# A change to a kernel

A Trainium2 kernel in Tile. Each change is traced through the code before it is run; then its result is given, and at the end why.

## The inputs

From the reference program:

~~~python
D_MODEL = 1024
BATCH = 1
SEQ = 256
DEPTH = 2
N_A_LAYERS = DEPTH // 2
N_B_LAYERS = DEPTH - N_A_LAYERS
DN_ALPHA = (2.0 * DEPTH) ** 0.25
DN_BETA = (8.0 * DEPTH) ** -0.25
LN_EPS = 1e-5
HEAD_NORM_EPS = 1e-6
MIX_WIDTH = D_MODEL
MEM_LEN = 256
MEM_HEADS = 4
MEM_HEAD_DIM = D_MODEL // 16
MEM_WIDTH = MEM_HEADS * MEM_HEAD_DIM
GLA_HEADS = 4
GLA_DV = (MIX_WIDTH - MEM_WIDTH) // GLA_HEADS
GLA_DK = GLA_DV // 2
GLA_GATE_RANK = 16
GLA_TAU = 16.0
GLA_CHUNK = 64
GLA_QK_WIDTH = GLA_HEADS * GLA_DK
GLA_V_WIDTH = GLA_HEADS * GLA_DV
DIL_PAIRS = ((128, 1), (512, 4), (2048, 16))
DIL_GROUPS = len(DIL_PAIRS)
DIL_SLOTS = 6
DIL_HEAD_DIM = (MIX_WIDTH - MEM_WIDTH) // DIL_SLOTS
DIL_BLOCK = 128
DIL_Q_WIDTH = DIL_GROUPS * DIL_SLOTS * DIL_HEAD_DIM
DIL_KV_WIDTH = DIL_SLOTS * DIL_HEAD_DIM
PEER_N_KEYS = 128
PEER_EXPERTS = PEER_N_KEYS * PEER_N_KEYS
PEER_HEADS = 8
PEER_TOPK = 16
PEER_QDIM = 256
PEER_HALF = PEER_QDIM // 2
PEER_TOKEN_BLOCK = 128
A_IN_WIDTH = A_M1
def setup_inputs(seed=0):
    out = dict(first_inputs(seed))
    for name, value in second_inputs(seed + 1).items():
        if name != "x":
            out[name + "_2"] = value
    return out
def setup_inputs(seed=0):
    import zlib
    import numpy as np
    out = dict(_drawn_inputs(seed))
    spreads = {}
    factors = {'a_b_gate': 6.52,
     'a_norm_g': 4.709,
     'nsa_cmp_pos_k_2': 24.504,
     'nsa_cmp_pos_v_2': 24.417,
     'nsa_cmp_w1_k_2': 3.265,
     'nsa_cmp_w2_k_2': 3.28,
     'moe_b_grp_2': 25.906,
     'moe_b_rt_2': 20.159}
    for name, (base, spread) in spreads.items():
        noise = np.random.default_rng([zlib.crc32(name.encode()), seed]).standard_normal(out[name].shape)
        drawn = base * np.exp(spread * noise) if base else spread * noise
        out[name] = jnp.asarray(drawn.astype(out[name].dtype))
    for name, factor in factors.items():
        out[name] = (out[name] * factor).astype(out[name].dtype)
    return out
~~~

## The kernel

This version passes the check below. Parts that the changes do not touch are left out, as marked.

~~~python
import math
from contextlib import ExitStack
import numpy as np
import concourse.bass as bass
import concourse.tile as tile
from concourse import mybir
F32 = mybir.dt.float32
F32R = mybir.dt.float32r
BF16 = mybir.dt.bfloat16
I32 = mybir.dt.int32
U32 = mybir.dt.uint32
AF = mybir.ActivationFunctionType
ALU = mybir.AluOpType
AX = mybir.AxisListType
D = 1024
S = 256
ALPHA = math.sqrt(2.0)
LN_EPS = 1e-5
HEAD_EPS = 1e-6
NEG = -1.0e30
RAW_N = 2048
PIECE_N = 1024
def panels(widths):
    out = []
    for c, w in enumerate(widths):
        kk = min(8, PIECE_N // w)
        k = 0
        while k < 8:
            n = min(kk, 8 - k)
            out.append((c, k, n, w))
            k += n
    return out
def load_units(sizes):
    out, cur, tot = [], [], 0
    for i, n in enumerate(sizes):
        if tot + n > RAW_N:
            out.append(cur)
            cur, tot = [], 0
        cur.append(i)
        tot += n
    out.append(cur)
    return out
# ... lines 43 to 55 left out
GLA_W = {"q": [96] * 4, "k": [96] * 4, "v": [512, 256], "r": [512, 256], "m": [128] * 2}
B_Q = [128] * 18
B_M = [128] * 2
KV_K = [128] * 6
KV_V = [512, 256]
PQ_W = [128] * 16
AB_W = [512, 512, 280, 512, 512, 512]
SB_QK = [128] * 16
SB_V = [512, 512]
RT_W = [20]
# ... lines 66 to 110 left out
CONST_OFF, CONST = const_table()
CONST_EARLY = CONST_OFF["sel"][0]
# ... lines 113 to 175 left out
class Net:
    def __init__(self, nc, tc, a, out, ctx):
# ... lines 178 to 180 left out
        self.const = e(tc.tile_pool(name="const", bufs=1))
        self.state = e(tc.tile_pool(name="state", bufs=1))
        self.sraw = e(tc.tile_pool(name="sraw", bufs=3))
        self.shl = e(tc.tile_pool(name="shl", bufs=4))
        self.w4 = e(tc.tile_pool(name="w4", bufs=4))
        self.sm = e(tc.tile_pool(name="sm", bufs=4))
        self.ps_mm = e(tc.tile_pool(name="ps_mm", bufs=4, space=bass.MemoryType.PSUM))
        self.ps_acc = e(tc.tile_pool(name="ps_acc", bufs=4, space=bass.MemoryType.PSUM))
        self.dram = e(tc.tile_pool(name="dram", bufs=1, space=bass.MemoryType.DRAM))
    def t(self, pool, shape, dt, tag, **k):
        self.n += 1
        return pool.tile(shape, dt, name=f"{tag}_{self.n}", tag=tag, **k)
    def mm(self):
        return self.t(self.ps_mm, [128, 512], F32, "mm")
    def acc(self):
        return self.t(self.ps_acc, [128, 512], F32, "acc")
    def small(self, n, tag, dt=F32, shape=None):
        return self.t(self.sm, shape or [128, n], dt, tag)
    def constants(self):
        nc = self.nc
        n = CONST_EARLY
        c = self.t(self.const, [128, n], F32, "c")
        nc.sync.dma_start(c, self.a["c"][:, 0:n])
        def col(k):
            o, w = CONST_OFF[k]
            return c[:, o : o + w]
        self.ident, self.iota = col("ident"), col("iota")
        self.tri, self.up, self.ntril = col("tri"), col("up"), col("ntril")
        self.identb = self.t(self.const, [128, 128], BF16, "identb")
        nc.vector.tensor_copy(self.identb, self.ident)
        self.causal = self.t(self.const, [128, 128], BF16, "causal")
        nc.vector.tensor_copy(self.causal, col("causal"))
        self.strict = self.t(self.const, [128, 128], BF16, "strict")
        nc.vector.tensor_copy(self.strict, col("strict"))
        self.trim = self.t(self.const, [128, 128], I32, "trim")
        nc.vector.tensor_scalar(self.trim, self.tri, 0.0, None, op0=ALU.is_gt)
        self.bias = {}
        for v in (LN_EPS, HEAD_EPS, 1.0):
            b = self.t(self.const, [128, 1], F32, "bias%d" % len(self.bias))
            nc.vector.memset(b, v)
            self.bias[v] = b
    def load_const(self, pool, key, dt=F32):
        o, w = CONST_OFF[key]
        r = self.t(pool, [128, w], F32, "cl_" + key)
        self.nc.sync.dma_start(r, self.a["c"][:, o : o + w])
        if dt == F32:
            return r
        b = self.t(pool, [128, w], dt, "clb_" + key)
        self.nc.vector.tensor_copy(b, r)
        return b
    def split_to(self, hi, lo, src):
        self.nc.scalar.copy(hi, src)
        self.nc.vector.tensor_tensor(lo, src, hi.bitcast(F32), op=ALU.subtract)
    def split(self, src, n):
        hi = self.t(self.shl, [128, PIECE_N], F32R, "hi")
        lo = self.t(self.shl, [128, PIECE_N], F32R, "lo")
        self.split_to(hi[:, :n], lo[:, :n], src)
        return hi, lo
    def raw(self):
        return self.t(self.sraw, [128, RAW_N], F32, "raw")
    def packed(self, name, widths):
        ps = panels(widths)
        off = 0
        for u in load_units([n * w for _, _, n, w in ps]):
            tot = sum(ps[i][2] * ps[i][3] for i in u)
            raw = self.raw()
            self.nc.sync.dma_start(
                raw[:, :tot], self.a[name][off : off + 128 * tot].rearrange("(p n) -> p n", p=128)
            )
            off += 128 * tot
            o = 0
            for i in u:
                c, k0, n, w = ps[i]
                hi, lo = self.split(raw[:, o : o + n * w], n * w)
                o += n * w
                for k in range(n):
                    yield c, k0 + k, hi[:, k * w : (k + 1) * w], lo[:, k * w : (k + 1) * w]
    def three(self, ps, l, r, start, stop, **k):
        mm = self.nc.tensor.matmul
        mm(ps, l[0], r[0], start=start, stop=False, **k)
        mm(ps, l[0], r[1], start=False, stop=False, **k)
        mm(ps, l[1], r[0], start=False, stop=stop, **k)
    def proj_tw(self, xT, name, widths, sink, first=False, between=None):
        late = []
        for c, k, hi, lo in self.packed(name, widths):
            if k == 0:
                ps = [self.mm(), self.mm()]
            w = widths[c]
            for t in range(2):
                args = (ps[t][:, :w], [z[:, k, t * 128 : (t + 1) * 128] for z in xT], (hi, lo), k == 0, k == 7)
                if t and first and c == 0:
                    late.append(args)
                else:
                    self.three(*args)
            if between and not late:
                between()
            if k == 7:
                while late:
                    self.three(*late.pop(0))
                sink(c, ps)
    def proj_wt(self, xT, name, widths, sink):
        for c, k, hi, lo in self.packed(name, widths):
            if k == 0:
                ps = self.mm()
            w = widths[c]
            self.three(ps[:w, :S], (hi, lo), [z[:, k, :] for z in xT], k == 0, k == 7)
            if k == 7:
                sink(c, ps)
    def hl(self, pool, n, tag):
        return [self.t(pool, [128, n, S], F32R, f"{tag}_{i}") for i in "hl"]
# ... lines 291 to 303 left out
    def residual_ln(self, x, y, idx, after):
        nc = self.nc
        gb = []
        for j in range(2):
            p = self.t(self.w4, [128, D], F32, "w4")
            nc.scalar.dma_start(p, self.a["ln"][idx[0] + j, idx[1] : idx[1] + 1, :].to_broadcast([128, D]))
            gb.append(p)
        for t in range(2):
            pre = self.t(self.w4, [128, D], F32, "w4")
            st = self.small(12, "st", shape=[128, 2, 6])
            for h in range(2):
                sl = slice(h * 512, (h + 1) * 512)
                nc.vector.scalar_tensor_tensor(
                    pre[:, sl], x[:, t, sl], ALPHA, y[t][h], op0=ALU.mult, op1=ALU.add
                )
                nc.vector.bn_stats(st[:, h], pre[:, sl])
            mv = self.small(2, "mv")
            nc.vector.bn_aggr(mv, st)
            sd = self.small(1, "sd")
            nc.scalar.activation(sd, mv[:, 1:2], AF.Sqrt, bias=self.bias[LN_EPS])
            nc.vector.scalar_tensor_tensor(pre, pre, mv[:, 0:1], gb[0], op0=ALU.subtract, op1=ALU.mult)
            rs = self.small(1, "rs")
            nc.vector.reciprocal(rs, sd)
            nc.vector.scalar_tensor_tensor(x[:, t, :], pre, rs, gb[1], op0=ALU.mult, op1=ALU.add)
            after(t)
    def rows(self, ap, r0):
        raw = self.raw()
        self.nc.sync.dma_start(
            raw.rearrange("p (j d) -> p j d", j=2), ap[r0 : r0 + 256].rearrange("(j p) d -> p j d", p=128)
        )
        for j in range(2):
            yield self.split(raw[:, j * D : (j + 1) * D], D)
    def row_mm(self, out, lt, w, first, last):
        for h in range(2):
            self.three(out[h], lt, [z[:, h * 512 : (h + 1) * 512] for z in w], first, last)
    def out_ln(self, x, cT, name, idx, pairs, after, between=None):
        bank = self.mm if between else self.acc
        y = [[bank(), bank()] for _ in range(2)]
        lhs = lambda k, t: [z[:, k, t * 128 : (t + 1) * 128] for z in cT]
        late = []
        for i, p in enumerate(pairs):
            for j, w in enumerate(self.rows(self.a[name], p * 256)):
                k, n = 2 * p + j, 2 * i + j
                self.row_mm(y[0], lhs(k, 0), w, n == 0, n == 7)
                late.append((k, n, w))
                if n < 4:
                    self.row_mm(y[1], lhs(k, 1), w, n == 0, n == 7)
                    late.pop()
                    if between:
                        between()
        for k, n, w in late:
            self.row_mm(y[1], lhs(k, 1), w, n == 0, n == 7)
        self.residual_ln(x, y, idx, after)
    def mem_kv(self, pool, l):
        km = self.t(pool, [128, 2, S], F32, "km")
        vm = self.t(pool, [128, 2, 256], F32, "vm")
        with self.tc.tile_pool(name=f"memT{l}", bufs=1) as p:
            mT = self.hl(p, 8, "memT")
            self.load_T("memT", mT)
            self.proj_wt(mT, f"mem_k{l}", [128, 128], lambda c, ps: self.nc.scalar.copy(km[:, c, :], ps[:, :S]))
            def sv(c, ps):
                for t in range(2):
                    self.nc.scalar.copy(vm[:, t, :], ps[t][:, :256])
            self.proj_tw(mT, f"mem_v{l}", [256], sv)
        return km, vm
    def load_T(self, name, hl, split=True):
        res = []
        for k in range(0, 8, 4):
            raw = self.raw()
            r = raw[:, : 4 * S].rearrange("p (k t) -> p k t", k=4)
            self.nc.sync.dma_start(r, self.a[name][:, k : k + 4, :])
            res.append(r)
            if split:
                self.split_to(hl[0][:, k : k + 4], hl[1][:, k : k + 4], r)
        return res
    def mem_attn(self, pool, l, qmT, cT):
        nc = self.nc
        kmT, vm = self.kv
        sc = 64 ** -0.5
        Ps = {}
        for half in range(2):
            r = slice(half * 64, half * 64 + 64)
            for t in range(2):
                tt = slice(t * 128, t * 128 + 128)
                ps = self.mm()
                for p in range(2):
                    nc.tensor.matmul(ps[:, p * S : (p + 1) * S], qmT[r, p, tt], kmT[r, p, :], start=True, stop=True)
                p3 = ps.rearrange("q (p m) -> q p m", p=2)
                mx = self.small(2, "mmx")
                nc.vector.tensor_reduce(mx, p3, axis=AX.X, op=ALU.max)
                nm = self.small(2, "mnm")
                nc.vector.tensor_scalar(nm, mx, -sc, None, op0=ALU.mult)
                P = self.t(self.w4, [128, 2, S], F32, "w4")
# ... lines 397 to 405 left out
                Ps[half, t] = P
        yield
        for half in range(2):
            r = slice(half * 64, half * 64 + 64)
            PT = self.t(pool, [128, 2, 2, S], F32, "memPT", bufs=1)
            for t in range(2):
                P = Ps[half, t]
# ... lines 413 to 429 left out
    def gla(self, xT, cT, ctx):
        nc = self.nc
        hg = self.hg
        pool = ctx.enter_context(self.tc.tile_pool(name="gla", bufs=1))
# ... lines 434 to 474 left out
        def sq(c, ps):
            nc.vector.scalar_tensor_tensor(qt[:, c], ps[:96, :S], sc, ebT[:, c], op0=ALU.mult, op1=ALU.mult)
        def sk(c, ps):
            nc.scalar.copy(kr[:, c], ps[:96, :S])
            nc.vector.tensor_tensor(kt[:, c], ps[:96, :S], nbT[:, c], op=ALU.mult)
# ... lines 480 to 482 left out
        def sgv(c, ps):
            for t in range(2):
                nc.scalar.copy(v[:, t, c * 512 : c * 512 + GLA_W["v"][c]], ps[t][:, : GLA_W["v"][c]])
# ... lines 486 to 492 left out
        for t in range(2):
# ... lines 494 to 497 left out
            A = pl([128, 4, 128], f"at{t}")
# ... lines 499 to 561 left out
        ma = self.mem_attn(pool, 0, qmT, cT)
        next(ma)
        def sr(c, ps):
            if c == 0:
                next(ma, None)
            w = GLA_W["r"][c]
            for t in range(2):
                r = pl([128, 512], "r", bufs=2)
                nc.scalar.activation(r[:, :w], ps[t][:, :w], AF.Silu)
                sl = slice(c * 512, c * 512 + w)
                nc.vector.tensor_tensor(mix[:, t, sl], mix[:, t, sl], r[:, :w], op=ALU.mult)
                self.to_T(mix, cT, k0=4 * c, n=w // 128, ts=(t,), src0=4 * c)
        self.proj_tw(xT, "gla_r", GLA_W["r"], sr)
    def dilated(self, xT, cT, ctx):
        nc = self.nc
        pool = ctx.enter_context(self.tc.tile_pool(name="dil", bufs=1))
# ... lines 578 to 584 left out
        def sv(c, ps):
            for t in range(2):
                nc.scalar.copy(v[:, t, c * 512 : c * 512 + KV_V[c]], ps[t][:, : KV_V[c]])
# ... lines 588 to 590 left out
        ma = self.mem_attn(pool, 1, qmT, cT)
        next(ma)
        sc = 128 ** -0.5
        def attend(s):
            res = []
            for t in range(2):
# ... lines 597 to 620 left out
                P = self.t(self.w4, [128, 3, 256], F32, "w4")
# ... lines 622 to 639 left out
        def combine(s, Pn):
            PT = pl([128, 3, 128], "PT", bufs=2)
# ... lines 642 to 654 left out
        def sq(c, ps):
            s, g = divmod(c, 3)
            nc.scalar.copy(qT[:, g * 6 + s], ps[:, :S])
            if c == 1:
                next(ma, None)
            if g == 2:
                pend.append((s, attend(s)))
                if len(pend) > 1:
                    combine(*pend.pop(0))
        self.proj_wt(xT, "b_q", B_Q, sq)
        combine(*pend.pop(0))
    def peer(self, l, x, xT, idx, ctx, after, R=10, SP=14):
        nc = self.nc
        pool = ctx.enter_context(self.tc.tile_pool(name=f"peer{l}", bufs=1))
# ... lines 669 to 675 left out
        def top16(src, n, best, where):
            nc.vector.max(best[:, 0:8], src)
            nc.vector.max_index(where[:, 0:8], best[:, 0:8], src)
            rep = self.small(128, "rep", shape=[128, 128])[:, :n]
            nc.vector.match_replace(rep, best[:, 0:8], src, -3.0e38)
            nc.vector.max(best[:, 8:16], rep)
            nc.vector.max_index(where[:, 8:16], best[:, 8:16], rep)
        def sq(hp, ps):
            q = pl([128, S], "q", bufs=3)
            nc.scalar.copy(q, ps[:, :S])
            s = self.acc()
            for t in range(2):
                nc.tensor.matmul(
                    s[:, t * 128 : (t + 1) * 128], q[:, t * 128 : (t + 1) * 128], sk[:, hp % 2, :], start=True, stop=True
                )
            for t in range(2):
                top16(s[:, t * 128 : (t + 1) * 128], 128, top[:, t, hp], tix[:, t, hp])
        gh = {}
        def first_H():
# ... lines 695 to 708 left out
            return g
        def hidden_w(c, between=lambda: None):
            for kh in range(2):
                raw = self.raw()
                nc.sync.dma_start(raw, self.a[f"peer_u{l}"][c, kh].rearrange("p k e -> p (k e)"))
                for i in range(2):
                    w = self.split(raw[:, i * 1024 : (i + 1) * 1024], 1024)
                    for k2 in range(2):
                        yield kh * 4 + i * 2 + k2, [z[:, k2 * 512 : (k2 + 1) * 512] for z in w]
                    between()
        def keep(c, src, f):
            g = pl([128, 4, S], "gs", bufs=2) if c < SP else pl([128, 4, S], "gh", bufs=R)
            for i in range(2):
                f(g[:, 2 * i : 2 * i + 2], src[i].rearrange("p (b t) -> p b t", b=2))
            if c < SP:
                nc.scalar.dma_start(Hd[c], g.rearrange("p b t -> p (b t)"))
            else:
                gh[c] = g
        def turn(g):
            ps = [self.mm(), self.mm()]
            for b in range(4):
                for t in range(2):
                    o = b % 2 * S + t * 128
                    nc.tensor.transpose(ps[b // 2][:, o : o + 128], g[:, t, b * 128 : (b + 1) * 128], self.ident)
            keep(0, ps, nc.scalar.copy)
        def H(c, between=lambda: None):
            ps = [self.mm(), self.mm()]
            for k, w in hidden_w(c, between):
                for b in range(4):
                    self.three(
                        ps[b // 2][:, b % 2 * S : (b % 2 + 1) * S], [z[:, b * 128 : (b + 1) * 128] for z in w],
                        [z[:, k] for z in xT], k == 0 and b % 2 == 0, k == 7, skip_group_check=True,
                    )
            keep(c, ps, lambda o, i: nc.scalar.activation(o, i, AF.Gelu))
        def back(c):
            gh[c] = pl([128, 4, S], "gh", bufs=R)
            nc.sync.dma_start(gh[c].rearrange("p b t -> p (b t)"), Hd[c])
# ... lines 746 to 749 left out
        def choose():
            for t in range(2):
                yield from pick(t)
            for t in range(2):
                yield from build_G(t)
        def pick(t):
            tv = top[:, t].rearrange("p (h a) i -> p h a i", a=2)
# ... lines 757 to 766 left out
            pos = pl([128, 8, 16], "pos", U32)
            yield 2.0
            for h in range(8):
                top16(cand[:, h], 72, best[:, h], pos[:, h])
                yield 2.0
            pf = pos.rearrange("p h k -> p (h k)")
            sh = pl([128, 3, 128], "sh", U32)
# ... lines 774 to 786 left out
            nc.vector.tensor_tensor(jb, pf, tmp, op=ALU.subtract)
            yield 2.0
            e = pl([128, 8, 16], "e")
            nc.vector.tensor_tensor(e, best, best[:, :, 0:1].to_broadcast([128, 8, 16]), op=ALU.subtract)
# ... lines 791 to 796 left out
            nc.vector.tensor_copy(tixf, tix[:, t])
            yield 2.0
            iab = work[:, :256].rearrange("p (a k) -> p a k", a=2)
            for a in range(2):
                for hh in range(2):
# ... lines 802 to 812 left out
                    nc.vector.tensor_reduce(iab[:, a, hh * 64 : (hh + 1) * 64], oh, axis=AX.X, op=ALU.add)
                    yield 2.0
            tt = slice(t * 128, (t + 1) * 128)
            ps = self.acc()
# ... lines 817 to 820 left out
            for i in (1, 2):
                nc.vector.tensor_scalar(slots[i + 2][:, tt], slots[i][:, tt], -1.0, None, op0=ALU.mult)
            yield 2.0
        iaT, ibT, gT, nibT, ngT = slots
        def build_G(t):
            for t0 in range(t * 128, (t + 1) * 128, 16):
                stage = pl([128, 128, 16], "at", bufs=2)
                for q in range(4):
# ... lines 829 to 848 left out
                    nc.scalar.copy(stage[:, :, 4 * q : 4 * q + 4], ps.rearrange("p (t a) -> p a t", t=4))
                    yield 1.2
                nc.scalar.dma_start(Gd[t0 // 16], stage.rearrange("p a t -> p (a t)"))
        at = {}
        G2 = []
        def prep(c):
            if c % 2 == 0:
                G2.append(pl([128, 16, 128], "G", bufs=2))
                nc.sync.dma_start(G2[-1], Gd[:, :, c * 64 : (c + 2) * 64].rearrange("k p f -> p k f"))
            G = G2[-1][:, :, c % 2 * 64 : (c % 2 + 1) * 64]
            g = gh.pop(c)
            g4 = g.rearrange("p a (k t) -> p a k t", k=16)
            nc.vector.tensor_tensor(g4, g4, G.rearrange("p k (a t) -> p a k t", a=4), op=ALU.mult)
            at[c] = pl([128, 2, 4, S], "at", F32R, bufs=2)
            self.split_to(at[c][:, 0], at[c][:, 1], g)
        out = []
        order = list(range(SP, 32)) + list(range(SP))
        def V(c):
            a = at.pop(c)
            if not out:
                out.extend([self.acc(), self.acc()] for _ in range(2))
            late = []
            for i in range(2):
                for j, w in enumerate(self.rows(self.a[f"peer_v{l}"], c * 512 + i * 256)):
                    b = i * 2 + j
                    for t in range(2):
                        args = (out[t], [a[:, z, b, t * 128 : (t + 1) * 128] for z in range(2)], w,
                                c == order[0] and b == 0, c == order[-1] and b == 3)
                        if t and c == order[-1]:
                            late.append(args)
                        else:
# ... lines 880 to 886 left out
        def drive():
            done[1] += step
            while done[0] < done[1]:
                u = next(gen, None)
                if u is None:
                    break
                done[0] += u
        for c in range(1, n1):
            H(c, drive)
        for _ in gen:
# ... lines 897 to 906 left out
    def scores(self, qT, kT, rows, gate):
        nc = self.nc
        sc = 64 ** -0.5
        res = []
        for t in range(2):
            tt = slice(t * 128, (t + 1) * 128)
            nk = 128 * (t + 1)
            per = 4 // (t + 1)
            P = self.t(self.w4, [128, 4, 256], F32, "w4")
            mx, nm, z, rz = [self.small(4, n) for n in ("cmx", "cnm", "cz", "crz")]
            banks = []
            for b in range(t + 1):
                ps = self.mm()
                p3 = ps.rearrange("q (j k) -> q j k", j=per)
                for i in range(per):
                    j = b * per + i
                    nc.tensor.matmul(p3[:, i], qT(j)[rows, tt], kT(j)[rows, :nk], start=i == 0, stop=False,
                                     skip_group_check=True)
                nc.tensor.matmul(
                    p3[:, :, nk - 128 : nk], self.identb, self.causal[:, None, :].to_broadcast([128, per, 128]),
                    start=False, stop=True, skip_group_check=True,
                )
                nc.vector.tensor_reduce(mx[:, b * per : (b + 1) * per], p3, axis=AX.X, op=ALU.max)
                banks.append(p3)
            nc.vector.tensor_scalar(nm, mx, -sc, None, op0=ALU.mult)
            for j in range(4):
                nc.scalar.activation(
                    P[:, j, :nk], banks[j // per][:, j % per], AF.Exp, bias=nm[:, j : j + 1], scale=sc,
                    accum_out=z[:, j : j + 1],
                )
            nc.vector.reciprocal(rz, z)
            if gate is not None:
                nc.vector.tensor_tensor(rz, rz, gate[t], op=ALU.mult)
            nc.vector.tensor_tensor(
                P[:, :, :nk], P[:, :, :nk], rz[:, :, None].to_broadcast([128, 4, nk]), op=ALU.mult
            )
            res.append(P)
        return res
    def turn(self, Ps, out):
        for t in range(2):
            for k in range(t + 1):
                pt = self.acc()
                for j in range(4):
                    self.nc.tensor.transpose(
                        pt[:, j * 128 : (j + 1) * 128], Ps[t][:, j, k * 128 : (k + 1) * 128], self.ident
                    )
                self.nc.scalar.copy(out[:, :, t + k, :], pt.rearrange("q (j t) -> q j t", j=4))
    def even(self, xT, cT, ctx):
        nc = self.nc
        pool = ctx.enter_context(self.tc.tile_pool(name="even", bufs=1))
# ... lines 957 to 984 left out
            r = pl([128, 2, 32], "r" + n)
            nc.vector.tensor_scalar(kk, ang, 1.0 / tau, quarter, op0=ALU.mult, op1=ALU.add)
            nc.vector.tensor_scalar(kk, kk, big, None, op0=ALU.add)
            nc.vector.tensor_scalar(kk, kk, big, None, op0=ALU.subtract)
            nc.vector.scalar_tensor_tensor(r, kk, -c1, ang, op0=ALU.mult, op1=ALU.add)
            nc.vector.scalar_tensor_tensor(r, kk, -c2, r, op0=ALU.mult, op1=ALU.add)
            nc.vector.scalar_tensor_tensor(r, kk, -c3, r, op0=ALU.mult, op1=ALU.add)
            pi32 = 3.1415925
            nc.vector.tensor_scalar(r, r, quarter * tau, pi32, op0=ALU.add, op1=ALU.min)
            nc.vector.tensor_scalar(r, r, -pi32, None, op0=ALU.max)
            nc.scalar.activation(r, r, AF.Sin)
            trig[n] = r
        nsin = pl([128, 2, 32], "nsin")
        nc.vector.tensor_scalar(nsin, trig["sin"], -1.0, None, op0=ALU.mult)
        def rope(ps, t, nh):
            n = nh * 64
            o = pl([128, 512], "rope", bufs=2)
            u = pl([128, 512], "ropeu", bufs=2)
            p4 = ps[:, :n].rearrange("p (h a d) -> p h a d", a=2, d=32)
            u4 = u[:, :n].rearrange("p (h a d) -> p h a d", a=2, d=32)
            nc.vector.tensor_tensor(
                o[:, :n].rearrange("p (h d) -> p h d", d=32), ps[:, :n].rearrange("p (h d) -> p h d", d=32),
                trig["cos"][:, t : t + 1, :].to_broadcast([128, 2 * nh, 32]), op=ALU.mult,
            )
            for a, sn in ((0, nsin), (1, trig["sin"])):
                nc.vector.tensor_tensor(
                    u4[:, :, a], p4[:, :, 1 - a], sn[:, t : t + 1, :].to_broadcast([128, nh, 32]), op=ALU.mult
                )
            nc.vector.tensor_tensor(o[:, :n], o[:, :n], u[:, :n], op=ALU.add)
            return o
        qaT, qmT, kmT = [pl([128, 4, S], n) for n in ("qaT", "qmT", "kmT")]
        kswT = pl([128, 2, S], "kswT")
        kvc = pl([128, 2, 2, 128], "kvc")
        vs = pl([128, 2, 2, 128], "vs")
        vm = pl([128, 2, 512], "vm")
        gate = pl([128, 2, 24], "gate")
        def to_pairs(o, dst, t, n, off=0):
            ps = self.acc()
            for j in range(n):
                nc.tensor.transpose(ps[:, j * 128 : (j + 1) * 128], o[:, off + j * 128 : off + (j + 1) * 128], self.ident)
            nc.scalar.copy(dst[:, :n, t * 128 : (t + 1) * 128], ps[:, : n * 128].rearrange("p (j t) -> p j t", j=n))
        jobs = []
        def go():
            while jobs:
                try:
                    return next(jobs[0])
                except StopIteration:
                    jobs.pop(0)
        def sink(c, ps):
            for t in range(2):
                if c in (1, 3, 4):
                    to_pairs(rope(ps[t], t, 8), {1: qaT, 3: qmT, 4: kmT}[c], t, 4)
                elif c == 0:
                    o = rope(ps[t], t, 6)
                    nc.vector.tensor_copy(kvc[:, 0, t], o[:, 0:128])
                    to_pairs(o, kswT, t, 2, off=128)
                    nc.scalar.copy(kvc[:, 1, t], ps[t][:, 384:512])
                elif c == 2:
                    nc.scalar.copy(vs[:, 0, t], ps[t][:, 0:128])
                    nc.scalar.copy(vs[:, 1, t], ps[t][:, 128:256])
                    nc.scalar.activation(gate[:, t], ps[t][:, 256:280], AF.Sigmoid)
                else:
                    nc.scalar.copy(vm[:, t], ps[t])
            if c in work:
                jobs.append(work[c]())
        kcT = pl([128, 15], "kcT")
        vc = pl([15, 128], "vc")
        def compress():
            kps, hs = [], []
            for i in range(2):
                ps = self.acc()
                for h in range(2):
                    for t in range(2):
                        for par in range(2):
                            nc.tensor.matmul(
                                ps[par * 64 : par * 64 + 64, h * 128 + t * 64 : h * 128 + t * 64 + 64],
                                kvc[:, i, t, h * 64 : (h + 1) * 64], sel[:, par * 64 : par * 64 + 64],
                                start=True, stop=True,
                            )
                kp = pl([128, 2, 128], "kp", bufs=2)
                nc.vector.tensor_copy(kp, ps[:, :256].rearrange("p (h u) -> p h u", h=2))
                kps.append(kp)
                yield
            for i, n in enumerate("kv"):
                k4 = kps[i].rearrange("p h (n s) -> p s h n", s=8)
                kx = pl([128, 2, 8, 2, 15], "kx", bufs=2)
                for g in range(2):
                    nc.vector.tensor_tensor(
                        kx[:, g], k4[:, :, :, g : g + 15],
                        cpos[:, i * 16 + g * 8 : i * 16 + g * 8 + 8][:, :, None, None].to_broadcast([128, 8, 2, 15]),
                        op=ALU.add,
                    )
                kf = kx.rearrange("p g s h n -> p (g s) (h n)")
                p1 = self.acc()
                for c in range(16):
                    nc.tensor.matmul(p1[:, :30], w1[n][:, c], kf[:, c], start=c == 0, stop=c == 15)
                h1 = pl([128, 30], "h1", bufs=2)
                nc.scalar.activation(h1, p1[:, :30], AF.Gelu_apprx_tanh)
                hs.append(h1)
                yield
            for i, n in enumerate("kv"):
                p3 = self.acc()
                for h in range(2):
                    hh = hs[i][:, h * 15 : (h + 1) * 15]
                    if n == "k":
                        nc.tensor.matmul(p3[h * 64 : h * 64 + 64, 0:15], w2[:, 0:64], hh, start=True, stop=True)
                    else:
                        nc.tensor.matmul(p3[0:15, h * 64 : (h + 1) * 64], hh, w2[:, 64:128], start=True, stop=True)
                if n == "k":
                    nc.vector.tensor_copy(kcT, p3[:, 0:15])
                else:
                    nc.vector.tensor_copy(vc, p3[0:15, 0:128])
            yield
        mm = lambda o, l, r, st, sp: nc.tensor.matmul(o, l, r, start=st, stop=sp, skip_group_check=True)
        def moba():
            Ps = []
            for h in range(2):
                Ps.append(
                    self.scores(lambda j: qmT[:, j], lambda j: kmT[:, j], slice(h * 64, h * 64 + 64), None)
                )
                for _ in range(4):
                    yield
            oms = []
            for half in range(2):
                om = pl([128, 4, 3, 128], "PT", bufs=3)
                self.turn(Ps[half], om)
                oms.append(om)
                yield
            for half in range(2):
                rows = slice(half * 64, half * 64 + 64)
                for pp in range(2):
                    ps = self.acc()
                    for i in range(2):
                        j = 2 * pp + i
                        a, b = i * S, i * S + 128
                        hs = slice((2 * j + half) * 64, (2 * j + half) * 64 + 64)
                        mm(ps[rows, a : a + S], vm[:, 0, hs], oms[half][:, j, 0:2, :], True, False)
                        mm(ps[rows, b : b + 128], vm[:, 1, hs], oms[half][:, j, 2, :], False, True)
                    k0 = 4 + 2 * pp
                    self.split_to(
                        cT[0][rows, k0 : k0 + 2, :], cT[1][rows, k0 : k0 + 2, :],
                        ps[rows].rearrange("q (j t) -> q j t", j=2),
                    )
                yield
        g4 = gate.rearrange("p t (h b) -> p t h b", b=3)
        sc = 64 ** -0.5
        def compressed(half):
            rows = slice(half * 64, half * 64 + 64)
            PC = pl([15, 4, S], "PC", bufs=2)
            es = []
            for t in range(2):
                tt = slice(t * 128, (t + 1) * 128)
                ps = self.acc()
                p3 = ps[:, :60].rearrange("q (j n) -> q j n", j=4)
                for j in range(4):
                    nc.tensor.matmul(p3[:, j], qaT[rows, j, tt], kcT[rows, :], start=j == 0, stop=False,
                                     skip_group_check=True)
                nc.tensor.matmul(
                    p3, self.identb, cadd[:, None, t * 15 : (t + 1) * 15].to_broadcast([128, 4, 15]),
                    start=False, stop=True, skip_group_check=True,
                )
                mx = self.small(4, "xmx")
                nc.vector.tensor_reduce(mx, p3, axis=AX.X, op=ALU.max)
                e = pl([128, 4, 15], "ce", bufs=4)
                nc.vector.tensor_tensor(e, p3, mx[:, :, None].to_broadcast([128, 4, 15]), op=ALU.subtract)
                nc.scalar.activation(e, e, AF.Exp, scale=sc)
                nc.vector.tensor_tensor(
                    e, e, cone[:, None, t * 15 : (t + 1) * 15].to_broadcast([128, 4, 15]), op=ALU.mult
                )
                z = self.small(4, "xz")
                nc.vector.tensor_reduce(z, e, axis=AX.X, op=ALU.add)
                nc.vector.tensor_scalar(z, z, 1e-30, None, op0=ALU.max)
                nc.vector.reciprocal(z, z)
                nc.vector.tensor_tensor(z, z, g4[:, t, half * 4 : half * 4 + 4, 0], op=ALU.mult)
                nc.vector.tensor_tensor(e, e, z[:, :, None].to_broadcast([128, 4, 15]), op=ALU.mult)
                es.append(e)
            def turn():
                for t, e in enumerate(es):
                    pt = self.acc()
                    for j in range(4):
                        nc.tensor.transpose(pt[0:15, j * 128 : (j + 1) * 128], e[:, j], self.ident)
                    nc.scalar.copy(
                        PC[:, :, t * 128 : (t + 1) * 128], pt[0:15, :].rearrange("q (j t) -> q j t", j=4)
                    )
                return PC
            return turn
        def unit(half, b):
            return self.scores(
                lambda j: qaT[:, j], lambda j: kswT[:, b], slice(half * 64, half * 64 + 64),
                [g4[:, t, half * 4 : half * 4 + 4, 1 + b] for t in range(2)],
            )
        def turned(Ps):
            o = pl([128, 4, 3, 128], "PT", bufs=3)
            self.turn(Ps, o)
            return o
        def nsa():
            order = [(h, b) for h in range(2) for b in range(2)]
            ahead = {order[0]: unit(*order[0])}
            yield
            for n, (half, b) in enumerate(order):
                if b == 0:
                    pc = compressed(half)
                    PT = []
                    yield
                if n + 1 < 4:
                    ahead[order[n + 1]] = unit(*order[n + 1])
                    yield
                PT.append(turned(ahead.pop((half, b))))
                yield
                if b == 0:
                    PC = pc()
                    yield
                    continue
                rows = slice(half * 64, half * 64 + 64)
                for pp in range(2):
                    ps = self.acc()
                    for i in range(2):
                        j = 2 * pp + i
                        a, c = i * S, i * S + 128
                        mm(ps[rows, a : a + S], vc[:, rows], PC[:, j], True, False)
                        for x in range(2):
                            mm(ps[rows, a : a + S], vs[:, x, 0, rows], PT[x][:, j, 0:2, :], False, False)
                            mm(ps[rows, c : c + 128], vs[:, x, 1, rows], PT[x][:, j, 2, :], False, x == 1)
                    self.split_to(
                        cT[0][rows, 2 * pp : 2 * pp + 2, :], cT[1][rows, 2 * pp : 2 * pp + 2, :],
                        ps[rows].rearrange("q (j t) -> q j t", j=2),
                    )
                    yield
        work = {0: compress, 2: nsa, 4: moba}
        self.proj_tw(xT, "ab_in", AB_W, sink, first=True, between=go)
        return go
    def stick(self, xT, cT, ctx):
        nc = self.nc
        pool = ctx.enter_context(self.tc.tile_pool(name="stick", bufs=1))
        pl = lambda shape, tag, dt=F32, **k: self.t(pool, shape, dt, tag, **k)
        none = pl([128, 128], "none")
        nc.vector.memset(none, -1.0)
        qT, kT = pl([128, 8, S], "qT"), pl([128, 8, S], "kT")
        v = pl([128, 2, D], "v")
        gens = []
        def go():
            if gens and next(gens[0], True):
                gens.pop(0)
        def sqk(c, ps):
            p = c // 2
            if c % 2 == 0:
                nc.scalar.mul(qT[:, p], ps[:, :S], 0.125)
            else:
                nc.scalar.copy(kT[:, p], ps[:, :S])
            go()
            if c % 4 == 3:
                gens.append(batch(p - 1))
                go()
        def sv(c, ps):
            for t in range(2):
                nc.scalar.copy(v[:, t, c * 512 : (c + 1) * 512], ps[t])
        mm = lambda o, l, r, st, sp: nc.tensor.matmul(o, l, r, start=st, stop=sp, skip_group_check=True)
        heads = [(p, half) for p in range(2) for half in range(2)]
        def batch(p0):
            zs = []
            n = S + 128
            L = pl([128, 4, n], "L", bufs=2)
            for i, (dp, half) in enumerate(heads):
                rows = slice(half * 64, half * 64 + 64)
                z = self.acc()
                p = p0 + dp
                B = z[:, S:n]
                mm(z[:, :S], kT[rows, p, 0:128], qT[rows, p, :], True, False)
                mm(B, kT[rows, p, 128:256], qT[rows, p, 128:256], False, False)
                mm(z[:, 0:128], self.identb, self.strict, False, False)
                mm(B, self.identb, self.strict, False, True)
                nc.scalar.activation(L[:, i], z[:, :n], AF.Abs)
                zs.append(z)
            nc.scalar.activation(L, L, AF.Exp, scale=-1.0)
            nc.scalar.activation(L, L, AF.Ln, bias=self.bias[1.0])
            for i, z in enumerate(zs):
                nc.vector.scalar_tensor_tensor(L[:, i], z[:, :n], 0.0, L[:, i], op0=ALU.max, op1=ALU.add)
            yield
            yield
            yield
            for i, z in enumerate(zs):
                mm(z[:, :S], self.ntril, L[:, i, :S], False, False)
                mm(z[:, 128:256], none, L[:, i, S:], False, False)
                mm(z[:, S:n], self.ntril, L[:, i, S:], False, True)
                nc.scalar.activation(L[:, i], z[:, :n], AF.Exp)
            yield
            o = self.mm() if p0 < 6 else self.acc()
            for i, (dp, half) in enumerate(heads):
                rows = slice(half * 64, half * 64 + 64)
                p, c0 = p0 + dp, dp * S
                hs = slice((2 * p + half) * 64, (2 * p + half) * 64 + 64)
                mm(o[rows, c0 : c0 + S], v[:, 0, hs], L[:, i, :S], True, False)
                mm(o[rows, c0 + 128 : c0 + 256], v[:, 1, hs], L[:, i, S:], False, True)
            self.split_to(
                cT[0][:, p0 : p0 + 2, :], cT[1][:, p0 : p0 + 2, :], o.rearrange("p (j t) -> p j t", j=2)
            )
            yield True
        self.proj_tw(xT, "sb_v", SB_V, sv, first=True)
        self.proj_wt(xT, "sb_qk", SB_QK, sqk)
        return go
    def first_max(self, pool, src, desc, n):
        TT, RD = self.nc.vector.tensor_tensor, self.nc.vector.tensor_reduce
        B4 = [128, 2, 4]
        m, r = [self.t(pool, [128, 2], F32, k + n) for k in "mr"]
        oh = self.t(pool, B4, F32, "oh" + n)
        d4 = desc[:, None, :].to_broadcast(B4)
        RD(m, src, axis=AX.X, op=ALU.max)
        TT(oh, src, m[:, :, None].to_broadcast(B4), op=ALU.is_equal)
        TT(oh, oh, d4, op=ALU.mult)
        RD(r, oh, axis=AX.X, op=ALU.max)
        TT(oh, d4, r[:, :, None].to_broadcast(B4), op=ALU.is_equal)
        return m, oh
    def route(self, pool, l, xT):
        nc = self.nc
        pl = lambda shape, tag, dt=F32, **k: self.t(pool, shape, dt, tag, **k)
        rb = pl([128, 20], "rb")
        nc.scalar.dma_start(rb, self.a[f"rt_b{l}"].to_broadcast([128, 20]))
        lg = pl([128, 2, 20], "lg")
        def sink(c, ps):
            for t in range(2):
                nc.vector.tensor_tensor(lg[:, t], ps[t][:, :20], rb, op=ALU.add)
        self.proj_tw(xT, f"rt_w{l}", RT_W, sink, first=True)
        TT, TS, RD = nc.vector.tensor_tensor, nc.vector.tensor_scalar, nc.vector.tensor_reduce
        B4 = [128, 2, 4]
        bc = lambda ap: ap[:, :, None].to_broadcast(B4)
        desc = pl([128, 4], "desc")
        TS(desc, self.iota[:, 0:4], -1.0, 4.0, op0=ALU.mult, op1=ALU.add)
        gl = lg[:, :, 0:4]
        gm, og = self.first_max(pool, gl, desc, "g")
        def combine():
            eg, zg = pl(B4, "eg"), pl([128, 2], "zg")
            TT(eg, gl, bc(gm), op=ALU.subtract)
            nc.scalar.activation(eg, eg, AF.Exp)
            RD(zg, eg, axis=AX.X, op=ALU.add)
            nc.vector.reciprocal(zg, zg)
            sel, tmp = pl(B4, "sel"), pl(B4, "stmp")
            for g in range(4):
                dst = sel if g == 0 else tmp
# ... lines 1323 to 1347 left out
    def moe(self, l, x, xT, idx, ctx, after):
        nc = self.nc
        pool = ctx.enter_context(self.tc.tile_pool(name=f"moe{l}", bufs=1))
        pl = lambda shape, tag, dt=F32, **k: self.t(pool, shape, dt, tag, **k)
        TT, TS, RD = nc.vector.tensor_tensor, nc.vector.tensor_scalar, nc.vector.tensor_reduce
        STT = nc.vector.scalar_tensor_tensor
        NW = 640
# ... lines 1355 to 1382 left out
        def gather(c0, n, dst):
            xs = [self.split(x[:, t, :], D) for t in range(2)]
            for k in range(8):
                ps = self.mm()
                for i, (t, z) in enumerate((t, z) for t in range(2) for z in range(2)):
                    mm(ps[:, :n], xs[t][z][:, k * 128 : (k + 1) * 128], perm[:, t, c0 : c0 + n],
                       start=i == 0, stop=i == 3)
                self.split_to(dst[0][:, k], dst[1][:, k], ps[:, :n])
# ... lines 1391 to 1393 left out
        def weights(w, dst):
            ps = self.mm()
            for t in range(2):
                mm(ps[:, :16], permf[:, t, w * 128 : (w + 1) * 128], comb[0][:, t], start=t == 0, stop=t == 1)
            nc.vector.tensor_copy(dst, ps[:, :16])
        permT = pl([128, 5, S], "permT", F32R)
        def prepare():
            comb.append(combine())
            for w in range(4):
                weights(w, cg[:, w])
            for w in range(5):
                ps = self.mm()
                for t in range(2):
                    nc.tensor.transpose(
                        ps[:, t * 128 : (t + 1) * 128], permf[:, t, w * 128 : (w + 1) * 128], self.ident
                    )
                nc.scalar.copy(permT[:, w], ps[:, :S])
# ... lines 1411 to 1432 left out
        def down(e, hl, out, first, last):
            for f, w in enumerate(self.rows(self.a[f"moe_d{l}"][e], 0)):
                self.row_mm(out, [z[:, f] for z in hl], w, first and f == 0, last and f == 1)
        def serve(w, lhs, c, experts):
            out = [self.acc(), self.acc()]
            hl = up(experts[0], lhs, c)
            for i, e in enumerate(experts):
                nx = up(experts[i + 1], lhs, c) if i + 1 < len(experts) else None
                down(e, hl, out, i == 0, nx is None)
                hl = nx
            for h in range(2):
                sl = slice(h * 512, (h + 1) * 512)
                self.split_to(yh[0][:, w, sl], yh[1][:, w, sl], out[h])
# ... lines 1446 to 1469 left out
    def new_xT(self):
        return self.hl(self.state, 8, "xT")
    def run(self, stages=None, x0=None):
# ... lines 1473 to 1475 left out
        load_x = lambda: nc.sync.dma_start(
            x, (self.a["x"] if x0 is None else x0).rearrange("(t p) d -> p t d", p=128)
        )
        if todo[0] != "mix0":
# ... lines 1480 to 1494 left out
        for i, st in enumerate(todo):
            n = int(st[-1])
            nxt = []
            def after(t):
                if i + 1 == len(todo):
                    nc.sync.dma_start(self.out[t * 128 : (t + 1) * 128, :], x[:, t, :])
                    return
                if not nxt:
                    nxt.append(self.new_xT())
                self.to_T(x, nxt[0], ts=(t,))
            with ExitStack() as ctx:
                if st[:3] == "mix":
                    cpool = ctx.enter_context(self.tc.tile_pool(name=f"cat{n}", bufs=1))
# ... lines 1508 to 1510 left out
                    def out_ln(rest=None):
                        if n == 0:
                            load_x()
                        self.out_ln(
                            x, cT, ("w_out0", "w_out1", "ab_out", "sb_out")[n], (0 if n < 2 else 4, n % 2),
                            ([3, 0, 1, 2], [3, 0, 1, 2], [0, 1, 2, 3], [0, 1, 2, 3])[n], after, rest,
                        )
# ... lines 1518 to 1529 left out
def kernel(**inputs):
# ... lines 1531 to 1534 left out
    aps = {
        k: nc.dram_tensor(f"in_{k}", v.shape, mybir.dt.from_np(v.dtype), kind="ExternalInput").ap()
        for k, v in arrays.items()
    }
    out = nc.dram_tensor("out_0_dram", (S, D), F32, kind="ExternalOutput").ap()
# ... lines 1540 to 1544 left out
~~~

## The check

Each version is built for the chip and then run in the instruction-level simulator with its race detector on. The run must end, and the outputs must be finite and agree with the reference within bounds. A version can fail by a data race, a semaphore race, a deadlock, NaN or inf, wrong values, a read of memory that it has not written, or a refusal by the build. The simulator fills memory that was never written with NaN and refuses most reads of bytes that still belong to an earlier tile. Tile gives a tile its slot at its first write; tiles of one tag take their slots in the order in which the code first writes them, while other ready work may be reordered; a deadlock over slots is found when the kernel is built.

## Change 1, to the kernel above

~~~diff
--- before.py
+++ after.py
@@ -228,6 +228,15 @@
         b = self.t(pool, [128, w], dt, "clb_" + key)
         self.nc.vector.tensor_copy(b, r)
         return b
+    def queue(self):
+        jobs = []
+        def go():
+            while jobs:
+                if next(jobs[0], True) is None:
+                    return True
+                jobs.pop(0)
+            return False
+        return jobs, go
     def split_to(self, hi, lo, src):
         self.nc.scalar.copy(hi, src)
         self.nc.vector.tensor_tensor(lo, src, hi.bitcast(F32), op=ALU.subtract)
@@ -351,6 +360,8 @@
                     late.pop()
                     if between:
                         between()
+                        while n == 3 and between():
+                            pass
         for k, n, w in late:
             self.row_mm(y[1], lhs(k, 1), w, n == 0, n == 7)
         self.residual_ln(x, y, idx, after)
@@ -1023,13 +1034,7 @@
             for j in range(n):
                 nc.tensor.transpose(ps[:, j * 128 : (j + 1) * 128], o[:, off + j * 128 : off + (j + 1) * 128], self.ident)
             nc.scalar.copy(dst[:, :n, t * 128 : (t + 1) * 128], ps[:, : n * 128].rearrange("p (j t) -> p j t", j=n))
-        jobs = []
-        def go():
-            while jobs:
-                try:
-                    return next(jobs[0])
-                except StopIteration:
-                    jobs.pop(0)
+        jobs, go = self.queue()
         def sink(c, ps):
             for t in range(2):
                 if c in (1, 3, 4):
@@ -1051,6 +1056,8 @@
         vc = pl([15, 128], "vc")
         def compress():
             kps, hs = [], []
+            yield
+            yield
             for i in range(2):
                 ps = self.acc()
                 for h in range(2):
@@ -1065,6 +1072,7 @@
                 nc.vector.tensor_copy(kp, ps[:, :256].rearrange("p (h u) -> p h u", h=2))
                 kps.append(kp)
                 yield
+            yield
             for i, n in enumerate("kv"):
                 k4 = kps[i].rearrange("p h (n s) -> p s h n", s=8)
                 kx = pl([128, 2, 8, 2, 15], "kx", bufs=2)
@@ -1082,6 +1090,7 @@
                 nc.scalar.activation(h1, p1[:, :30], AF.Gelu_apprx_tanh)
                 hs.append(h1)
                 yield
+            yield
             for i, n in enumerate("kv"):
                 p3 = self.acc()
                 for h in range(2):
@@ -1098,11 +1107,12 @@
         mm = lambda o, l, r, st, sp: nc.tensor.matmul(o, l, r, start=st, stop=sp, skip_group_check=True)
         def moba():
             Ps = []
+            yield
             for h in range(2):
                 Ps.append(
                     self.scores(lambda j: qmT[:, j], lambda j: kmT[:, j], slice(h * 64, h * 64 + 64), None)
                 )
-                for _ in range(4):
+                for _ in range(2):
                     yield
             oms = []
             for half in range(2):
@@ -1179,6 +1189,7 @@
             return o
         def nsa():
             order = [(h, b) for h in range(2) for b in range(2)]
+            yield
             ahead = {order[0]: unit(*order[0])}
             yield
             for n, (half, b) in enumerate(order):
@@ -1221,10 +1232,7 @@
         nc.vector.memset(none, -1.0)
         qT, kT = pl([128, 8, S], "qT"), pl([128, 8, S], "kT")
         v = pl([128, 2, D], "v")
-        gens = []
-        def go():
-            if gens and next(gens[0], True):
-                gens.pop(0)
+        gens, go = self.queue()
         def sqk(c, ps):
             p = c // 2
             if c % 2 == 0:
@@ -1278,7 +1286,6 @@
             self.split_to(
                 cT[0][:, p0 : p0 + 2, :], cT[1][:, p0 : p0 + 2, :], o.rearrange("p (j t) -> p j t", j=2)
             )
-            yield True
         self.proj_tw(xT, "sb_v", SB_V, sv, first=True)
         self.proj_wt(xT, "sb_qk", SB_QK, sqk)
         return go
~~~

### Trace

1. The hunks, in order.
- A new method `queue` returns `jobs, go`. `go` returns True after one yielded step, pops a finished job and goes on to the next, and returns False when the list is empty.
- In `out_ln`, after `between()`, the line `while n == 3 and between(): pass` drains the rest. It touches whatever the jobs touch.
- In `even`, the local `jobs`/`go` become `self.queue()`.
- `compress` gets two leading yields, one after the `kp` loop and one after the `h1` loop.
- `moba` gets one leading yield, and 2 yields instead of 4 after each `scores`.
- `nsa` gets one leading yield.
- In `stick`, `gens, go = self.queue()` replaces the old pair, and the `yield True` at the end of `batch` goes.
No tile, tag, shape, operand or engine instruction is added. Only the place of existing instructions in the program can change.

2. Does the new `go` behave as the old one in `even`? The old one returned None on a yield, popped on StopIteration and looped. The new one tests `next(jobs[0], True) is None`. Every yield in `compress`, `nsa` and `moba` is bare, so it gives None, and a finished generator gives True and is popped. The stepping is the same. `proj_tw` calls `between()` and ignores the result. How `run` passes `rest` is left out; `out_ln(rest)` is printed and hands it on as `between`.

3. How many `go` calls does `proj_tw` make over `AB_W`? It calls when `between and not late`. With `first=True`, column 0 puts the t=1 arguments in `late` from k=0, and `late` is emptied only at k=7 after the test, so column 0 makes none. Columns 1 to 5 make 8 each, the eighth at k=7 before `sink(c, ps)`. `compress` is queued after column 0, `nsa` after column 2, `moba` after column 4.

4. `compress` by hand. Calls 1 and 2 do nothing. Call 3 makes `kp` for i=0 and call 4 for i=1. Call 5 is the added yield. Calls 6 and 7 make `h1` for k and v. Call 8 is the added yield. Call 9 (column 2, k=0) writes `kcT` and `vc`, and call 10 ends the job. Its input `kvc` is written in `sink(0)`. Is `kcT` ready for `compressed`? `nsa` is appended only in `sink(2)`, seven calls after call 9. That holds. Tags `kp`, `kx` and `h1` have two buffers and two tiles each, so idle yields cannot overfill them.

5. `nsa` by hand. Yields: 1 leading, 1 after the first `unit`, 4 for n=0 (`compressed`, `unit`, `turned`, `pc`), 4 for n=1 (`unit`, `turned`, two `pp`), 4 for n=2, 3 for n=3. The sum is 17, against 16 before. Columns 3 and 4 supply 16. Column 5, k=0 supplies the 17th, which is the `pp` = 1 piece of half 1. Its inputs `qaT`, `kswT`, `vs` and `gate` come from sinks 1, 0, 2 and 2, all earlier. It writes `cT` blocks 0 to 3, first read in `out_ln` with k=0, after column 5.

6. `moba` by hand, where the order matters. It reads `qmT` (sink 3), `kmT` (sink 4) and `vm` (sink 5). Column 5, k=1: `nsa` ends and is popped, and `moba` gives its leading yield. k=2: `scores` for h=0. k=3: idle. k=4: `scores` for h=1. k=5: idle. k=6: `self.turn(Ps[0], om)`. k=7: the turn of half 1. Then `sink(5)` writes `vm` by `nc.scalar.copy(vm[:, t], ps[t])`.
Would one step fewer let the `vm` matmul come before its writer? Yes, so the count is checked again: 17 - 16 = 1 call for `nsa`, then 1 + 2 + 2 + 2 = 7 for `moba`, 8 in all, exactly those of column 5. The first `vm` read is at the ninth call, n=0 in `out_ln`, after `sink(5)`. It holds with no call to spare.

7. `out_ln` for this stage. n=0: the half 0 products and splits. n=1: half 1. n=2: `moba` ends, list empty, False. n=3: False, and the added `while` calls once more and stops. `pairs` is [0, 1, 2, 3], so k equals n. `moba` writes `cT` blocks 4 to 7 through `k0 = 4 + 2 * pp`, and those are first read at n=4. Written before read.

8. PSUM slots. In `out_ln` with `between`, `y` takes four `mm` tiles, all first written at n=0 because `n < 4` does both rows. Any `self.mm()` in a later job step would wait for `residual_ln`, which follows it. Does a step there ask for one? `moba` at n=0 and n=1 uses `ps = self.acc()`. Both `scores` calls, which use `mm`, are at k=2 and k=4 of column 5. There the projection holds 2 of 4 slots; t=0 takes the third, and t=1 takes the fourth and the one that the t=0 `Exp` reads release. Those reads precede in the code and depend only on work that precedes them. No cycle.

9. Tag `w4`, four slots. `nsa` has at most two units live, 4 `P` tiles, and its last `turned` comes before `moba` starts. `moba` then takes 2 + 2, and both pairs are transposed by k=7, before the `gb` tiles of `residual_ln`. Tag `PT`, three slots: the fifth and sixth tiles, `om`, need readers of the second and third `PT`, which are the `pp` matmuls of n=1 and n=3; both precede. Tag `ce` has 4 tiles for 4 slots.

10. `stick`. The final part of `batch` now ends by StopIteration, and `go` would start the next job in the same call. Is one waiting? Batch(0) is appended at c=3 and its first part runs. c=4 and c=5 are idle, c=6 runs the `ntril` part, c=7's first `go()` runs the output part, pops and finds the list empty. Only then does `gens.append(batch(2))` run, followed by `go()`. The same holds at c=11 and c=15. The instruction order is unchanged, so four `z` in `acc` never meet a second four.

11. Batch(6) starts at c=15. In `out_ln`: n=0 and n=1 idle, n=2 does the exponentials, n=3 the output part, with `o` from `self.acc()` since `p0 < 6` is false. The four `z` have been read by `AF.Exp` by then, so a slot is free. It writes blocks 6 and 7, read at n=6 and n=7. `go` returns False and the drain stops. `v` was filled by `sb_v` before `sb_qk`.

12. The drain's name `n` is the local of `k, n = 2 * p + j, 2 * i + j`, and `late.pop()` has already run, so `late` is not disturbed. For stages without `rest` the `if between` guard skips it. The drain cannot loop for ever, since each generator is finite and `go` ends in False.

13. Weighing. No read moves ahead of its writer, no slot cycle forms, and no operand changes. The riskiest access is the `vm` read in `moba`, which closes because `sink(5)` runs after the eighth call of column 5 and the read is in the ninth. The remaining doubt is the unseen part of `run` around `rest`. The forecast is a pass.

Verdict before the run: it passes the check (chance of passing: 94 in 100).

### Result

The version passed the check.

## Why change 1 passed

A near version read memory that it had not written, or went out of bounds:

~~~text
RuntimeError: Attempt to read data for sbuf tensor cT_h_2790_19204 (id: 2300) accessed memory that's potentially conflicting with
  - tix_1685_11153 (line 192, 
~~~

From that version to this one:

~~~diff
--- before.py
+++ after.py
@@ -229,4 +229,13 @@
         self.nc.vector.tensor_copy(b, r)
         return b
+    def queue(self):
+        jobs = []
+        def go():
+            while jobs:
+                if next(jobs[0], True) is None:
+                    return True
+                jobs.pop(0)
+            return False
+        return jobs, go
     def split_to(self, hi, lo, src):
         self.nc.scalar.copy(hi, src)
@@ -352,4 +361,6 @@
                     if between:
                         between()
+                        while n == 3 and between():
+                            pass
         for k, n, w in late:
             self.row_mm(y[1], lhs(k, 1), w, n == 0, n == 7)
@@ -1024,11 +1035,5 @@
                 nc.tensor.transpose(ps[:, j * 128 : (j + 1) * 128], o[:, off + j * 128 : off + (j + 1) * 128], self.ident)
             nc.scalar.copy(dst[:, :n, t * 128 : (t + 1) * 128], ps[:, : n * 128].rearrange("p (j t) -> p j t", j=n))
-        jobs = []
-        def go():
-            while jobs:
-                try:
-                    return next(jobs[0])
-                except StopIteration:
-                    jobs.pop(0)
+        jobs, go = self.queue()
         def sink(c, ps):
             for t in range(2):
@@ -1108,5 +1113,5 @@
                     self.scores(lambda j: qmT[:, j], lambda j: kmT[:, j], slice(h * 64, h * 64 + 64), None)
                 )
-                for _ in range(4):
+                for _ in range(2):
                     yield
             oms = []
@@ -1228,8 +1233,5 @@
         qT, kT = pl([128, 8, S], "qT"), pl([128, 8, S], "kT")
         v = pl([128, 2, D], "v")
-        gens = []
-        def go():
-            if gens and next(gens[0], True):
-                gens.pop(0)
+        gens, go = self.queue()
         def sqk(c, ps):
             p = c // 2
@@ -1285,5 +1287,4 @@
                 cT[0][:, p0 : p0 + 2, :], cT[1][:, p0 : p0 + 2, :], o.rearrange("p (j t) -> p j t", j=2)
             )
-            yield True
         self.proj_tw(xT, "sb_v", SB_V, sv, first=True)
         self.proj_wt(xT, "sb_qk", SB_QK, sqk)
~~~

The tightest place is `moba`, which alone writes `cT` blocks 4 to 7. `out_ln` reads them from n=4 but calls `between()` only while `n < 4`. The rule comes from the code: a generator not finished in those calls never emits its remaining instructions.

`nsa` uses 17 calls, the last at column 5, k=0. That leaves `moba` 7 calls in column 5 and 4 in `out_ln`, 11 in all. In the passing version its yields are 1 + 2 + 2 + 2 + 2 = 9. The halves that write `cT` run at its calls 8 and 9, n=0 and n=1. Call 8 also comes after `sink(5)` has written `vm`.

The near version kept `for _ in range(4)` and had no drain. The writing halves were its calls 12 and 13, so neither was emitted. The message names a read of `cT_h` on bytes conflicting with `tix`, an older tile of `top16`'s index results. The reader is likely `row_mm` at n=4; the message shows no instruction.

By these counts `for _ in range(2)` alone would be enough here; that version was not run. The line `while n == 3 and between()` finds an empty list and acts as a guard. The near version with only the drain added: not run.

On a chip. No chip run of this version is shown, and a pass in the simulator leaves that open.

The trace in hindsight. The forecast was right. Steps 5, 6 and 7 decided it: 17 calls for `nsa`, `moba` starting at column 5, k=1, the first `vm` read at n=0 after `sink(5)`, and blocks 4 to 7 written before n=4. Recounted, these numbers hold, as do the slot counts of steps 8 and 9 and the `stick` schedule of steps 10 and 11. The trace did not work out that the old four yields, without the drain, would leave the writes unemitted, though its counts give that at once. Step 2 and step 13 left open how the omitted `run` passes `rest`; the pass settles that the jobs finish in this build.

To carry over. When yields are added to or removed from generators that emit instructions between matmuls, count the calls the host loops supply against each generator's yields: the first step that reads an input must fall after that input's writer, and the last writing step before the first reader and no later than the last call.
